# A change to a kernel

A Trainium2 kernel in Tile for eight cores. Each change is traced through the code before it is run; then its result is given, and at the end why.

## The inputs

From the reference program:

~~~python
D_MODEL = 1024
BATCH = 1
SEQ = 1024
DEPTH = 1
GRID_W = 64
Q_BLOCK = 128
ROPE_THETA = 10000.0
EPS = 1e-6
MLA_HEADS = 8
MLA_NOPE_DIM = 64
MLA_ROPE_DIM = 32
MLA_V_DIM = 64
Q_LORA_RANK = 256
KV_LORA_RANK = 128
GQA_HEADS = 8
GQA_KV_HEADS = 2
GQA_HEAD_DIM = 64
IN_COLS = (Q_LORA_RANK, KV_LORA_RANK, MLA_ROPE_DIM,
           GQA_HEADS * GQA_HEAD_DIM, GQA_KV_HEADS * GQA_HEAD_DIM, GQA_KV_HEADS * GQA_HEAD_DIM)
D_IN = sum(IN_COLS)
MLA_OUT = MLA_HEADS * MLA_V_DIM
GQA_OUT = GQA_HEADS * GQA_HEAD_DIM
D_MIX = MLA_OUT + GQA_OUT
D_FF = 2816
N_MOD = 9
kernel_name = "hybrid_mla_gqa_macaron_adaln_encoder"
_drawn_inputs = setup_float32
def setup_float32(seed: int = 0) -> dict:
    key = jax.random.key(0)
    ks = jax.random.split(key, 24)
    D, L = D_MODEL, DEPTH
    def w(k, shape, fan_in, mult=1.0):
        return jax.random.normal(k, shape, jnp.float32) * (fan_in ** -0.5) * mult
    def gain(k, shape):
        return 1.0 + 0.02 * jax.random.normal(k, shape, jnp.float32)
    return {
        "x": jax.random.normal(ks[0], (BATCH, SEQ, D), jnp.float32),
        "c": jax.random.normal(ks[1], (BATCH, D), jnp.float32),
        "w_ada": w(ks[2], (L, D, N_MOD * D), D, 0.5),
        "b_ada": 0.02 * jax.random.normal(ks[3], (L, N_MOD * D), jnp.float32),
        "g_ffn1": gain(ks[4], (L, D)),
        "w1_gu": w(ks[5], (L, D, 2 * D_FF), D),
        "w1_down": w(ks[6], (L, D_FF, D), D_FF),
        "g_mix": gain(ks[7], (L, D)),
        "w_in": w(ks[8], (L, D, D_IN), D),
        "g_q_lat": gain(ks[9], (L, Q_LORA_RANK)),
        "w_uq": w(ks[10], (L, Q_LORA_RANK, MLA_HEADS * (MLA_NOPE_DIM + MLA_ROPE_DIM)), Q_LORA_RANK),
        "g_kv_lat": gain(ks[11], (L, KV_LORA_RANK)),
        "w_ukv": w(ks[12], (L, KV_LORA_RANK, MLA_HEADS * (MLA_NOPE_DIM + MLA_V_DIM)), KV_LORA_RANK),
        "g_qhead": gain(ks[13], (L, GQA_HEAD_DIM)),
        "g_khead": gain(ks[14], (L, GQA_HEAD_DIM)),
        "g_out_mla": gain(ks[15], (L, MLA_OUT)),
        "g_out_gqa": gain(ks[16], (L, GQA_OUT)),
        "w_out": w(ks[17], (L, D_MIX, D), D_MIX),
        "g_ffn2": gain(ks[18], (L, D)),
        "w2_gu": w(ks[19], (L, D, 2 * D_FF), D),
        "w2_down": w(ks[20], (L, D_FF, D), D_FF),
        "g_final": gain(ks[21], (D,)),
    }
def setup_float32(seed=0):
    import zlib
    import numpy as np
    out = dict(_drawn_inputs(seed))
    spreads = {}
    factors = {'g_ffn1': 8.0,
     'g_mix': 8.0,
     'g_q_lat': 8.0,
     'g_kv_lat': 8.0,
     'g_qhead': 8.0,
     'g_khead': 8.0,
     'g_out_mla': 64.0,
     'g_out_gqa': 64.0,
     'g_ffn2': 22.379,
     'g_final': 7.561}
    for name, (base, spread) in spreads.items():
        noise = np.random.default_rng([zlib.crc32(name.encode()), seed]).standard_normal(out[name].shape)
        drawn = base * np.exp(spread * noise) if base else spread * noise
        out[name] = __import__('jax').numpy.asarray(drawn.astype(out[name].dtype))
    for name, factor in factors.items():
        out[name] = (out[name] * factor).astype(out[name].dtype)
    return out
def setup_inputs():
    return {k: jnp.asarray(v).astype(jnp.bfloat16) for k, v in setup_float32(0).items()}
~~~

## The kernel

This version passes the check below. Parts that the changes do not touch are left out, as marked.

~~~python
import numpy as np
import ml_dtypes
import concourse.bass as bass
import concourse.tile as tile
from concourse import mybir
from concourse.libnrt import PhysicalAddress, logical_to_physical_core_id, get_dma_mask_from_physical
BF = mybir.dt.bfloat16
F32 = mybir.dt.float32
HF = mybir.dt.float16
I32 = mybir.dt.int32
AF = mybir.ActivationFunctionType
ALU = mybir.AluOpType
AX = mybir.AxisListType
POOL = mybir.EngineType.Pool
GROUPS = [list(range(8))]
EPS = 1e-6
CORES = ("core_a", "core_b", "hbm")
HALF = 1408
def input_shard_spec():
    return {
        "x": (None, ("core_a", "core_b"), None),
        "c": (None, CORES),
        "w_ada": (None, CORES, None),
        "w1_down": (None, "hbm", None),
    }
def _peer(arm, r):
    phys = logical_to_physical_core_id(arm.logical - arm.logical % 8 + r, arm.node_id_4)
    pa = PhysicalAddress.from_phys(phys, arm.node_id_4)
    return dict(pid=pa.pnc, routing_id=pa.rid, dma_engine_mask=get_dma_mask_from_physical(arm.pa.phys, phys))
def _rope_table():
    pos = np.arange(1024)
    row, col = (pos // 64).astype(np.float32), (pos % 64).astype(np.float32)
    def angles(dim):
        ad = dim // 2
        inv = 10000.0 ** (-(np.arange(ad // 2, dtype=np.float32) * 2.0 / ad))
        return row[:, None] * inv[None], col[:, None] * inv[None]
    parts = []
    for dim in (64, 32):
        ar, ac = angles(dim)
        parts.append(np.concatenate([np.cos(ar), np.cos(ar), np.cos(ac), np.cos(ac)], 1))
        parts.append(np.concatenate([-np.sin(ar), np.sin(ar), -np.sin(ac), np.sin(ac)], 1))
    return np.concatenate(parts, 1).astype(np.float32)
def kernel(tc, ins, outs):
    nc = tc.nc
    V, S, G, PE = nc.vector, nc.scalar, nc.gpsimd, nc.tensor
# ... lines 46 to 49 left out
    with root:
        root.enter_context(tc.manual_schedule(engines={POOL, mybir.EngineType.SP}))
        def pool(name, bufs=1, **kw):
            return root.enter_context(tc.sbuf_pool(name=name, bufs=bufs, **kw))
        per = pool("per")
        ring = pool("ring", bufs=11)
        def wtile(name):
            return ring.tile([128, 4096], BF, name=name, tag="w")
        ident = per.tile([128, 128], BF, name="ident")
        identh = per.tile([128, 128], HF, name="identh")
        identf = per.tile([128, 128], F32, name="identf")
        onesh = per.tile([128, 128], HF, name="onesh")
        onesb = per.tile([128, 1], BF, name="onesb")
        rows2 = per.tile([32, 128], BF, name="rows2")
        rows = per.tile([128, 128], BF, name="rows")
        vecT = per.tile([128, 107], F32, name="vecT")
        modT = per.tile([128, 72], F32, name="modT")
        gt1 = per.tile([128, 8], F32, name="gt1")
        gt2 = per.tile([128, 8], F32, name="gt2")
        Am = per.tile([128, 8], F32, name="Am")
        A2 = per.tile([128, 8], F32, name="A2")
        A1 = per.tile([128, 8], F32, name="A1")
        qgT = [per.tile([128, 4, 128], HF, name=f"qgT{q}") for q in range(2)]
        qmT = [per.tile([128, 4, 128], HF, name=f"qmT{q}") for q in range(2)]
        rope = per.tile([128, 192], F32, name="rope")
        gq = per.tile([128, 64], BF, name="gq")
        gk = per.tile([128, 64], BF, name="gk")
        gfin = per.tile([128, 1024], BF, name="gfin")
        x1T = per.tile([128, 8, 128], F32, name="x1T")
        hT = per.tile([128, 8, 128], HF, name="hT")
        Rs = per.tile([128, 128], HF, name="Rs")
        oT = per.tile([128, 8, 128], HF, name="oT")
        x2T = per.tile([128, 8, 128], F32, name="x2T")
        act2a = per.tile([128, 4, 128], HF, name="act2a")
        w_reg = per.tile([128, 9216], BF, name="w_reg")
        wada = w_reg[:, :9216]
        w_out = w_reg[:, :8192].rearrange("p (k f) -> p k f", k=8)
        wsrc = per.tile([128, 512], BF, name="wsrc")
        w_uq = per.tile([128, 2, 768], BF, name="w_uq")
        w_uk = per.tile([128, 8, 128], BF, name="w_uk")
        w_ukv = per.tile([128, 8, 2, 64], BF, name="w_ukv")
        kT_m = per.tile([128, 8, 8, 128], HF, name="kT_m")
        v_m = per.tile([128, 8, 8, 65], BF, name="v_m")
        kT_g = per.tile([128, 8, 2, 128], HF, name="kT_g")
        v_g = per.tile([128, 8, 2, 65], BF, name="v_g")
        mg1 = per.tile([128, 8, 16], F32, name="mg1")
        mg2 = per.tile([128, 8, 24], F32, name="mg2")
        mg3 = per.tile([128, 8, 32], F32, name="mg3")
# ... lines 98 to 100 left out
        hneg = per.tile([128, 8], F32, name="hneg")
        V.memset(hneg[:], -0.5)
        def rpow(out, v, n, part=slice(None)):
            G.tensor_tensor(out, v, hneg[part, :n], op=ALU.pow)
        def allgather(pairs, stream, pre=None):
            dsts = [d for d, _ in pairs]
            with tc.collective(replica_groups=GROUPS, shared_outs=dsts, sems=len(pairs), stream=stream) as cc:
                if pre is not None:
                    pre()
                incs = []
                for s, (dst, src) in zip(cc.sems, pairs):
                    pat = "R p f -> S p R f" if len(src.shape) == 2 else "R p a f -> S p R a f"
                    incs.append(cc.remote_dma_broadcast_einops(dst, src, remote_sem=s, repeat=pat))
                for s, inc, dst in zip(cc.sems, incs, dsts):
                    cc.wait_inc(s, inc, acquire=[dst])
        early_cm = tc.sbuf_pool(name="early", bufs=1)
        early = early_cm.__enter__()
        cT = early.tile([128, 1], BF, name="cT")
        xT = early.tile([128, 8, 128], BF, name="xT")
        yrecv = early.tile([128, 8, 128], HF, name="yrecv")
        xp = early.tile([128, 1024], BF, name="xp")
        xo = early.tile([128, 1024], BF, name="xo")
        V.memset(wsrc[:], 0.0)
        warm_act = small.tile([128, 1], F32, name="warm_act")
# ... lines 125 to 130 left out
        nc.sync.dma_start(out=xp[:], in_=ins["x"][0, bass.ds((1 - par) * 128, 128), :])
        def load_rows(eng, t, lo, n, ap):
            eng.dma_start(out=t[lo:lo + n, :], in_=ap.rearrange("(r p) -> r p", p=128))
        G.dma_start(out=ident[:], in_=ident_d[:, :])
        load_rows(G, rows, 0, 72, ins["b_ada"][0, :])
# ... lines 136 to 139 left out
        def load_w1(lst, nm, base, i, gate=False):
            t = wtile(f"w1{nm}{i}")[:].rearrange("p (k f) -> p k f", k=8)[:, :, :g1w[i]]
            if gate:
                G.memset(t[0:1, 0, 0:1], 0.0)
            nc.sync.dma_start(out=t, in_=ins["w1_gu"][0, :, bass.ds(par * HALF + (base + g1o[i]), g1w[i])].rearrange("(k p) f -> p k f", p=128))
            lst.append(t)
        load_w1(wa1, "a", 0, 0)
        def loads_2():
# ... lines 148 to 159 left out
            for i in range(3):
                n = min(4, 11 - 4 * i)
                t = wtile(f"w1d{i}")[:].rearrange("p (k f) -> p k f", k=4)[:, :n, :]
                nc.sync.dma_start(out=t, in_=ins["w1_down"][0, i * 512:i * 512 + n * 128, :].rearrange("(k p) f -> p k f", p=128))
                wd1.append(t)
            for i in range(3):
                n = min(3, 8 - 3 * i)
                t = wtile(f"win{i}")[:, :n * 1184].rearrange("p (k f) -> p k f", k=n)
                win_dma.append((t, ins["w_in"][0, i * 384:i * 384 + n * 128, :].rearrange("(k p) f -> p k f", p=128)))
                w_in.extend(t[:, k, :] for k in range(n))
            for t, src in win_dma[:2]:
                nc.sync.dma_start(out=t, in_=src)
            nc.sync.dma_start(out=w_ukv[:], in_=ins["w_ukv"][0].rearrange("p (h a f) -> p h a f", h=8, a=2))
            nc.sync.dma_start(out=gfin[0:1, :], in_=ins["g_final"][:].unsqueeze(0))
            nc.sync.dma_start(out=rope[:], in_=rope_d[bass.ds(pid * 128, 128), :])
            nc.sync.dma_start(out=gq[:], in_=ins["g_qhead"][0:1, :].to_broadcast([128, 64]))
            nc.sync.dma_start(out=gk[:], in_=ins["g_khead"][0:1, :].to_broadcast([128, 64]))
        def loads_3():
            t, src = win_dma[2]
            G.memset(wada[0:1, 5120:5121], 0.0)
            nc.sync.dma_start(out=wada[:, 5120:9216], in_=ins["w_ada"][0, :, 5120:9216])
            nc.sync.dma_start(out=t, in_=src)
            nc.sync.dma_start(out=w_uq[:], in_=ins["w_uq"][0].rearrange("(k p) f -> p k f", p=128))
# ... lines 183 to 187 left out
        def bank(p, dt=F32, name="bk"):
            return p.tile([128, 512] if dt == F32 else [128, 1024], dt, name=name, tag="bk")
        cth = small.tile([128, 1], F32, name="cth")
        cact = small.tile([128, 1], F32, name="cact")
        chl = small.tile([128, 2], BF, name="chl")
        chalf = small.tile([128, 1], F32, name="chalf")
# ... lines 194 to 198 left out
        def ada(lo, n, gath, stream, ps=None):
            ps = ps if ps is not None else bank(ps1)
            for m in range(n):
                PE.matmul(ps[:, 2 * m:2 * m + 2], lhsT=wada[:, (lo + m) * 128:(lo + m + 1) * 128], rhs=chl[:], start=True, stop=True)
            mp = small.tile([128, 32], F32, name="mp", tag="mp")
            V.tensor_reduce(mp[:, :n], ps[:, :2 * n].rearrange("p (m s) -> p m s", s=2), axis=AX.X, op=ALU.add)
            if stream is None:
                return mp[:, :n]
            return lambda: allgather([(gath[:], mp[:, :n])], stream)
        def mods(lo, n, gath):
            V.tensor_reduce(modT[:, lo:lo + n], gath[:].rearrange("p r m -> p m r"), axis=AX.X, op=ALU.add)
            V.tensor_tensor(modT[:, lo:lo + n], modT[:, lo:lo + n], vecT[:, lo:lo + n], op=ALU.add)
        def warm(n, ps=None):
            ps = ps if ps is not None else bank(ps1)
            for _ in range(n):
                PE.matmul(ps[:], lhsT=wsrc[:, 0:128], rhs=wsrc[:], start=True, stop=True)
# ... lines 215 to 217 left out
        ssx = small.tile([128, 3], F32, name="ssx")
        vsx = small.tile([128, 2], F32, name="vsx")
        rsx = small.tile([128, 2], F32, name="rsx")
        junk = early.tile([128, 1024], F32, name="junk")
        junk2 = early.tile([128, 512], F32, name="junk2")
# ... lines 223 to 230 left out
        V.scalar_tensor_tensor(vsx[:, 0:1], ssx[:, 0:1], EPS, ssx[:, 2:3], op0=ALU.add, op1=ALU.add)
        rpow(rsx[:], vsx[:], 2)
        warm(8)
        mods(0, 16, mg1)
        V.scalar_tensor_tensor(A1[:], modT[:, 8:16], 1.0, vecT[:, 72:80], op0=ALU.add, op1=ALU.mult)
        dgx = early.tile([128, 2, 128], HF, name="dgx")
# ... lines 237 to 247 left out
        h1T = early.tile([128, 8, 256], HF, name="h1T")
# ... lines 249 to 256 left out
        act1 = early.tile([128, 11, 256], HF, name="act1")
        def glu(ps, dst):
            th = tmp.tile([128, 256], F32, name="th", tag="th")
            u = tmp.tile([128, 256], F32, name="u", tag="u")
            S.activation(th[:], ps[:, 0:256], AF.Tanh, scale=0.5)
            V.scalar_tensor_tensor(u[:], th[:], 1.0, ps[:, 0:256], op0=ALU.add, op1=ALU.mult)
            V.scalar_tensor_tensor(dst, u[:], 1.0 / 32, ps[:, 256:512], op0=ALU.mult, op1=ALU.mult)
        def up1(ps, wt, o, cc_):
            for k in range(8):
                PE.matmul(ps[:, o:o + 256], lhsT=wt[:, k, cc_ * 128:(cc_ + 1) * 128], rhs=h1T[:, k, :], start=(k == 0), stop=(k == 7))
# ... lines 267 to 298 left out
        ysend = early.tile([128, 8, 128], HF, name="ysend")
        order = tc.manual_schedule(engines={mybir.EngineType.PE})
        order.__enter__()
        def down1(j, lo, ps, o, start, stop):
            for k in range(11):
                PE.matmul(ps[:, o:o + 128], lhsT=wd1[k // 4][:, k % 4, j * 128:(j + 1) * 128], rhs=act1[:, k, lo:lo + 128], start=(start and k == 0), stop=(stop and k == 10))
        for qs in ((0, 1), (2,), (3,)):
            pd = {q: bank(ps1) for q in qs}
# ... lines 307 to 324 left out
        class NormT:
            def __init__(self, ss, xs, A, sh, xa, dst):
                self.ss, self.xs, self.A, self.sh, self.xa, self.dst = ss, xs, A, sh, xa, dst
                self.t = {}
            def square(self, j):
                t = self.t[j] = sq.tile([128, 128], BF, name="sqt", tag="sqt")
                S.activation(t[:], self.xs[:, j, :], AF.Square, scale=1.0 / 32)
            def scale(self, j, E):
                if E is S:
                    S.activation(self.xa[:, j, 0:128], self.xs[:, j, :], AF.Copy, scale=self.A[:, j:j + 1])
                else:
                    E.tensor_scalar(self.xa[:, j, 0:128], self.xs[:, j, :], self.A[:, j:j + 1], None, op0=ALU.mult)
            def stat(self, j):
                PE.matmul(self.ss[:, 0:1], lhsT=self.t[j][:], rhs=onesb[:], start=(j == 0), stop=(j == 7))
            def rstd(self, between=None):
                vs = small.tile([128, 2], F32, name="vs", tag="vs")
                V.tensor_scalar(vs[:, 0:1], self.ss[:, 0:1], EPS, None, op0=ALU.add)
                rpow(vs[:, 1:2], vs[:, 0:1], 1)
                if between is not None:
                    between()
                self.dg = small.tile([128, 128], HF, name="dg", tag="dg")
                V.tensor_scalar(self.dg[:], identh[:], vs[:, 1:2], None, op0=ALU.mult)
            def spread(self, R):
                PE.matmul(R[:, :128], lhsT=onesh[:], rhs=self.dg[:], start=True, stop=True)
                V.tensor_copy(Rs[:], R[:, :128])
            def apply(self):
                for lo, n_ in ((0, 2), (2, 3), (5, 3)):
                    V.tensor_tensor(self.dst[:, lo:lo + n_, :], self.xa[:, lo:lo + n_, 0:128], Rs[:].unsqueeze(1).to_broadcast([128, n_, 128]), op=ALU.mult)
                    for j in range(lo, lo + n_):
                        if j % 2:
                            V.tensor_scalar(self.dst[:, j, :], self.dst[:, j, :], self.sh[:, j:j + 1], None, op0=ALU.add)
                        else:
                            S.activation(self.dst[:, j, :], self.dst[:, j, :], AF.Identity, bias=self.sh[:, j:j + 1])
# ... lines 358 to 361 left out
        def own1(j):
            b, o = slot[j]
            down1(j, 128, own[b], o, o == 0, False)
        def add1(b, js):
            n_ = 128 * len(js)
            PE.matmul(own[b][:, :n_], lhsT=identh[:], rhs=yrecv[:, js[0]:js[0] + len(js), :], start=False, stop=True)
            for j in js:
                V.scalar_tensor_tensor(x1T[:, j, :], own[b][:, slot[j][1]:slot[j][1] + 128], gt1[:, j:j + 1], xT[:, j, :], op0=ALU.mult, op1=ALU.add)
                n1.square(j)
            for j in js:
                n1.scale(j, V)
# ... lines 373 to 392 left out
        for i in range(6):
            n = min(512, 2816 - 512 * i)
            for lst, base, nm in ((wa2, 0, "a"), (wb2, 2816, "b")):
                w2q.append((lst, f"w2{nm}{i}", n, ins["w2_gu"][0, :, base + i * 512:base + i * 512 + n].rearrange("(k p) f -> p k f", p=128)))
        def load_w2(n_tiles, gate=False, parts=None):
            for _ in range(n_tiles):
                if parts == (1,):
                    t, src = half
                else:
                    lst, nm, n, src = w2q.pop(0)
                    t = wtile(nm)[:].rearrange("p (k f) -> p k f", k=8)[:, :, :n]
                    lst.append(t)
                    half[:] = t, src
                if gate:
                    G.memset(t[0:1, 4 if parts else 0, 0:1], 0.0)
                    gate = False
                if parts is None:
                    nc.sync.dma_start(out=t, in_=src)
                for p_ in parts or ():
                    nc.sync.dma_start(out=t[:, 4 * p_:4 * p_ + 4, :], in_=src[:, 4 * p_:4 * p_ + 4, :])
        half = []
        def loads_4():
            G.memset(w_out[0:1, 0, 0:1], 0.0)
            nc.sync.dma_start(out=w_out, in_=ins["w_out"][0].rearrange("(k p) f -> p k f", p=128))
            load_w2(1, parts=(1,))
            load_w2(len(w2q))
            for i in range(6):
                n = min(4, 22 - 4 * i)
                t = wtile(f"w2d{i}")[:].rearrange("p (k f) -> p k f", k=4)[:, :n, :]
                nc.sync.dma_start(out=t, in_=ins["w2_down"][0, i * 512:i * 512 + n * 128, :].rearrange("(k p) f -> p k f", p=128))
                wd2.append(t)
        load_w2(1)
        load_w2(1)
        mid_cm = tc.sbuf_pool(name="mid", bufs=1, reuse_waits="tile")
        mid = mid_cm.__enter__()
        GCq = mid.tile([128, 64], HF, name="GCq")
        GSq = mid.tile([128, 64], HF, name="GSq")
        GCk = mid.tile([128, 64], F32, name="GCk")
        GSk = mid.tile([128, 64], F32, name="GSk")
        def halves(ap, w):
            return ap.rearrange("p (b s w) -> p b s w", b=2, s=2)
        def table(gc, gs, g):
            V.tensor_tensor(gc[:], rope[:, 0:64], g[:], op=ALU.mult)
            for s_ in range(2):
                V.tensor_tensor(halves(gs[:], 16)[:, :, s_, :], halves(rope[:, 64:128], 16)[:, :, s_, :], halves(g[:], 16)[:, :, 1 - s_, :], op=ALU.mult)
        vsg = mid.tile([128, 2, 65], BF, name="vsg")
        ksg = mid.tile([64, 2, 128], HF, name="ksg")
        vsm = mid.tile([128, 8, 65], BF, name="vsm")
        ksm = mid.tile([96, 8, 128], HF, name="ksm")
        kpe = mid.tile([128, 128], HF, name="kpe")
        mBg = mid.tile([128, 136], HF, name="mBg")
        mBm = mid.tile([128, 136], HF, name="mBm")
        qgn = mid.tile([128, 8, 64], HF, name="qgn")
        qmn = mid.tile([128, 800], HF, name="qmn")
        sj = mid.tile([128, 256], BF, name="sj")
        ada3 = []
        psa = bank(ps1)
        def n1_between():
            table(GCk, GSk, gk)
            ada3.append(ada(40, 32, mg3, None, psa))
        n1.rstd(n1_between)
        warm(2, wb1_)
# ... lines 455 to 467 left out
        def rope_sum(E, t1, t2, src, H, D, C, Sn):
            w = D // 4
            E.tensor_tensor(t1, src, C.unsqueeze(1).to_broadcast([128, H, D]), op=ALU.mult)
            def v5(ap, s_):
                return ap.rearrange("p h (b s w) -> p h b s w", b=2, s=2)[:, :, :, s_, :]
            for s_ in range(2):
                sn = Sn.rearrange("p (b s w) -> p b s w", b=2, s=2)[:, :, s_, :].unsqueeze(1).to_broadcast([128, H, 2, w])
                E.tensor_tensor(v5(t2, s_), v5(src, 1 - s_), sn, op=ALU.mult)
            return t1, t2
        def f32t(nm, H, D, tag=None, dt=F32):
            if tag is not None:
                return mid.tile([128, H * D], dt, name=nm, tag=tag)[:].rearrange("p (h d) -> p h d", h=H)
            return mid.tile([128, H, D], dt, name=nm)[:]
        C32, S32 = rope[:, 128:160], rope[:, 160:192]
        ssk = mid.tile([128, 2], F32, name="ssk")
        rsk = mid.tile([128, 2], F32, name="rsk")
        ssq = mid.tile([128, 8], F32, name="ssq")
        rsq = mid.tile([128, 8], F32, name="rsq")
        pzk, pzq, pzl, pzu, pzr = [bank(ps1) for _ in range(5)]
        def zmm(*cols):
            for k in range(8):
                for ps, lo, n in cols:
                    PE.matmul(ps[:, :n], lhsT=hT[:, k, :], rhs=w_in[k][:, lo:lo + n], start=(k == 0), stop=(k == 7))
        zmm((pzk, 928, 256))
        zmm((pzq, 416, 256))
# ... lines 493 to 500 left out
        V.tensor_scalar(ssk[:], ssk[:], EPS, None, op0=ALU.add)
        rpow(rsk[:], ssk[:], 2)
        tk1, tk2 = rope_sum(V, f32t("tk1", 2, 64), f32t("tk2", 2, 64), zk2, 2, 64, GCk[:], GSk[:])
        V.tensor_tensor(tk1, tk1, tk2, op=ALU.add)
        kn = mid.tile([128, 2, 64], HF, name="kn")
# ... lines 506 to 509 left out
        def q_copy(q):
            hh = slice(q * 4, q * 4 + 4)
            S.activation(qsq[q], qv3[q], AF.Square, scale=0.125)
            S.copy(zq2[:, hh, :], qv3[q])
        zl2 = mid.tile([128, 128], HF, name="zl2")
        zu2 = mid.tile([128, 256], HF, name="zu2")
        zp2 = f32t("zp2", 1, 32)
        ssl = mid.tile([128, 2], F32, name="ssl")
        rsl = mid.tile([128, 2], F32, name="rsl")
# ... lines 519 to 523 left out
        def q_stat(q):
            hh = slice(q * 4, q * 4 + 4)
            V.tensor_reduce(ssq[:, hh], qsq[q], axis=AX.X, op=ALU.add)
            V.tensor_scalar(ssq[:, hh], ssq[:, hh], EPS, None, op0=ALU.add)
        def q_rs(q):
            hh = slice(q * 4, q * 4 + 4)
            rpow(rsq[:, hh], ssq[:, hh], 4)
        def q_rot(q):
            hh = slice(q * 4, q * 4 + 4)
            rope_sum(V, t1[:, hh, :], t2[:, hh, :], zq2[:, hh, :], 4, 64, GCq[:], GSq[:])
            V.tensor_tensor(t1[:, hh, :], t1[:, hh, :], t2[:, hh, :], op=ALU.add)
# ... lines 535 to 542 left out
        for s_, dst, src in ((1, kT_g[0:64], ksg[:]), (2, v_g[:], vsg[:])):
            kvg_inc.append(kvg.remote_dma_broadcast_einops(dst, src, remote_sem=kvg.sems[s_], repeat="R p a f -> S p R a f"))
        load_w2(1, True)
        load_w2(1, parts=(0,))
# ... lines 547 to 553 left out
        dgl = mid.tile([128, 2, 128], HF, name="dgl")
        kvT = mid.tile([128, 128], HF, name="kvT")
        qlT = mid.tile([128, 2, 128], HF, name="qlT")
        qflat = qgn[:].rearrange("p h d -> p (h d)")
        psts = [bank(ps1, HF)]
        def q_half(q):
            hh = slice(q * 4, q * 4 + 4)
            V.tensor_tensor(qgn[:, hh, :], t1[:, hh, :], rsq[:, hh].unsqueeze(2).to_broadcast([128, 4, 64]), op=ALU.mult)
            for h in range(4):
                o = (q * 4 + h) * 64
                w_ = 64 if h == 3 else 128
                PE.transpose(psts[q][:w_, h * 128:(h + 1) * 128], qflat[:, o:o + w_], identh[:])
        def q_evac(E, lo, n):
            q = lo // 4
            E(qgT[q][0:64, lo % 4:lo % 4 + n, :], psts[q][0:64, (lo % 4) * 128:(lo % 4 + n) * 128].rearrange("p (h t) -> p h t", h=n))
        gql = mid.tile([128, 2], F32, name="gql")
        S.activation(sj[:], pzu[:, :256], AF.Square, scale=1.0 / 16, accum_out=ssl[:, 1:2])
        S.copy(zu2[:], pzu[:, :256])
        G.tensor_scalar(ssl[:, 0:1], ssl[:, 0:1], EPS, None, op0=ALU.add)
        rpow(rsl[:, 0:1], ssl[:, 0:1], 1)
        q_half(0)
        q_stat(1)
# ... lines 576 to 582 left out
        G.tensor_scalar(ssl[:, 1:2], ssl[:, 1:2], EPS, None, op0=ALU.add)
        rpow(rsl[:, 1:2], ssl[:, 1:2], 1)
        G.tensor_tensor(dgl[:, 1, :], identh[:], rsl[:, 1:2].to_broadcast([128, 128]), op=ALU.mult)
        def lat_kv(pl):
            PE.matmul(pl[:, 0:128], lhsT=zl2[:], rhs=dgl[:, 0, :], start=True, stop=True)
            S.activation(kvT[:], pl[:, 0:128], AF.Copy, scale=vecT[:, 106:107])
        def q_half1(ps):
            psts.append(ps)
            q_half(1)
        def lat_q(pl):
            for k in range(2):
                PE.matmul(pl[:, k * 128:128 + k * 128], lhsT=zu2[:, k * 128:(k + 1) * 128], rhs=dgl[:, 1, :], start=True, stop=True)
            for k in range(2):
                S.activation(qlT[:, k, :], pl[:, k * 128:128 + k * 128], AF.Copy, scale=gql[:, k:k + 1])
        ps1_cm.__exit__(None, None, None)
        osbs = [mid.tile([128, 512], HF, name=f"osb{g}", tag=f"ta{g + 1}") for g in (0, 1)]
        ssos = [mid.tile([128, 3], F32, name=f"sso{g}") for g in (0, 1)]
        with tc.sbuf_pool(name="ptp", bufs=3) as ptp, tc.psum_pool(name="pS", bufs=2, reuse_waits="tile") as pS, tc.psum_pool(name="pT", bufs=2, reuse_waits="tile") as pT, \
                tc.psum_pool(name="pO", bufs=1, reuse_waits="tile") as pO:
            def heads():
                for h in range(8):
                    kv = h // 4
                    yield dict(h=h, K=128, row=64, qT=qgT[h // 4][:, h % 4, :], mB=(mBg, mBm)[h % 2], kT=lambda lo, n, kv=kv: kT_g[:, lo:lo + n, kv, :],
                               v=lambda kt, kv=kv: v_g[:, kt, kv, :], scale=1.0, oc=4, gcol=100)
                for h in range(8):
                    yield dict(h=h, K=128, row=96, qT=qmT[h // 4][:, h % 4, :], mB=(mBg, mBm)[h % 2], kT=lambda lo, n, h=h: kT_m[:, lo:lo + n, h, :],
                               v=lambda kt, h=h: v_m[:, kt, h, :], scale=1.0, oc=0, gcol=96)
            def score_mm(d):
                h, K = d["h"], d["K"]
                ps = d["s"] = pS.tile([128, 1024], F32, name="s", tag="s")
                for q in range(2):
                    PE.matmul(ps[:, q * 512:(q + 1) * 512], lhsT=d["qT"][0:K, :], rhs=d["kT"](q * 4, 4), start=True, stop=True)
            def smax(d):
                V.tensor_reduce(d["mB"][:, d["row"] + d["h"]:d["row"] + d["h"] + 1], d["s"][:], axis=AX.X, op=ALU.max)
            def rowmax(d):
                pm = d["pm"] = d["s"][:, 0:128]
                PE.matmul(pm, lhsT=d["mB"][:, d["h"]:d["h"] + 128], rhs=identh[:], start=True, stop=True)
            def rowcopy(d):
                row = d["row"]
                S.copy(d["qT"][row:row + 1, :], d["pm"][row:row + 1, :])
            def scoresT(d, q):
                if q == 0:
                    d["pt"] = ptp.tile([128, 8, 128], BF, name="pt", tag="pt")
                st = d["st"] = pT.tile([128, 4, 128], F32, name="st", tag="st")
                for i in range(4):
                    PE.matmul(st[:, i, :], lhsT=d["kT"](q * 4 + i, 1).rearrange("p o t -> p (o t)"), rhs=d["qT"][0:d["K"], :], start=True, stop=True)
            def expo(d, q):
                S.activation(d["pt"][:, q * 4:q * 4 + 4, :], d["st"][:], AF.Exp)
            state = {}
            def values(d):
                h = d["h"]
                if h % 4 == 0:
                    state["o"] = pO.tile([128, 4, 65], F32, name="o", tag="o")
                o = d["o"] = state["o"]
                for kt in range(8):
                    PE.matmul(o[:, h % 4, :], lhsT=d["pt"][:, kt, :], rhs=d["v"](kt), start=(kt == 0), stop=(kt == 7))
            def finish(d, lo, n, col):
                o = d["o"]
                rc = small.tile([128, 4], F32, name="rc", tag="rc")
                V.reciprocal(rc[:, 0:n], o[:, lo:lo + n, 64])
                c0 = ((d["h"] // 4) * 4 + lo) * 64
                V.tensor_tensor(d["osb"][:, c0:c0 + n * 64].rearrange("p (h d) -> p h d", h=n), o[:, lo:lo + n, 0:64], rc[:, 0:n].unsqueeze(2).to_broadcast([128, n, 64]), op=ALU.mult)
                if n == 1:
                    V.scalar_tensor_tensor(sj[:, 0:64], d["osb"][:, c0:c0 + 64], 1.0 / 512, d["osb"][:, c0:c0 + 64], op0=ALU.mult, op1=ALU.mult, accum_out=d["sso"][:, col:col + 1])
                    return None
                return lambda: S.activation(sj[:, 0:n * 64], d["osb"][:, c0:c0 + n * 64], AF.Square, scale=512 ** -0.5, accum_out=d["sso"][:, col:col + 1])
            def norm_o(d, E):
                vso = small.tile([128, 2], F32, name="vso", tag="vso")
# ... lines 651 to 653 left out
                else:
                    G.tensor_tensor(vso[:, 0:1], d["sso"][:, 0:1], d["sso"][:, 1:2], op=ALU.add)
                    G.tensor_scalar(vso[:, 0:1], vso[:, 0:1], EPS, None, op0=ALU.add)
                rpow(vso[:, 1:2], vso[:, 0:1], 1)
                dgo = small.tile([128, 128], HF, name="dgo", tag="dgo")
                if E is V:
# ... lines 660 to 664 left out
            def transpose_o(d, cs, pools, defer=False):
                pos = []
                for q, c_ in enumerate(cs):
                    if q < len(pools):
                        pos.append(pools[q]())
                    PE.matmul(pos[q % len(pools)][:, q // len(pools), :], lhsT=d["osb"][:, c_ * 128:(c_ + 1) * 128], rhs=d["dgo"][:], start=True, stop=True)
                for q, c_ in enumerate(cs):
# ... lines 672 to 674 left out
                    else:
                        def on_v(po=po, c_=c_):
                            V.tensor_scalar(oT[:, d["oc"] + c_, :], po, vecT[:, d["gcol"] + c_:d["gcol"] + c_ + 1], None, op0=ALU.mult)
                        late_v.append(on_v) if defer else on_v()
            def opm():
                return pO.tile([128, 4, 128], F32, name="ot", tag="pm")
            def transpose_q(q):
                pst = pO.tile([128, 1024], HF, name="qt", tag="pm")
                for h in range(4):
                    o = (q * 4 + h) * 96
                    PE.transpose(pst[:, h * 128:(h + 1) * 128], qmn[:, o:o + 128], identh[:])
                def ev(E, b):
                    E(qmT[q][0:96, b:b + 2, :], pst[0:96, b * 128:b * 128 + 256].rearrange("p (h t) -> p h t", h=2))
                ev(S.copy, 0)
                late_v.append(lambda: ev(V.tensor_copy, 2))
            def mla_k(q):
                psK = pT.tile([128, 512], F32, name="psK", tag="st")
                for h in range(4):
                    PE.matmul(psK[:, h * 128:(h + 1) * 128], lhsT=w_uk[:, q * 4 + h, :], rhs=kvT[:], start=True, stop=False)
                    PE.matmul(psK[:, h * 128:(h + 1) * 128], lhsT=kpe[:], rhs=identh[:], start=False, stop=True)
                S.copy(ksm[:, q * 4:q * 4 + 4, :], psK[0:96, :].rearrange("p (h t) -> p h t", h=4))
            def mla_v():
                psV = pT.tile([128, 512], F32, name="psV", tag="st")
                PE.matmul(psV[:], lhsT=kvT[:], rhs=w_ukv[:, :, 1, :], start=True, stop=True)
                S.copy(vsm[:, :, 0:64], psV[:].rearrange("p (h d) -> p h d", h=8))
            qmv = qmn[:, :768].rearrange("p (h d) -> p h d", h=8)
            qp2 = f32t("qp2", 8, 32)
            tqs = [f32t("tq1", 8, 32, "pa"), f32t("tq2", 8, 32, "pb")]
            def mla_q(q):
                psq = pO.tile([128, 512], F32, name="psq", tag="pm")
                for k in range(2):
                    PE.matmul(psq[:, :384], lhsT=qlT[:, k, :], rhs=w_uq[:, k, q * 384:(q + 1) * 384], start=(k == 0), stop=(k == 1))
                src = psq[:, :384].rearrange("p (h d) -> p h d", h=4)
                S.copy(qmv[:, q * 4:q * 4 + 4, 0:64], src[:, :, 0:64])
                late_v.append(lambda: V.tensor_copy(qp2[:, q * 4:q * 4 + 4, :], src[:, :, 64:96]))
            def q_rope(q):
                hh = slice(q * 4, q * 4 + 4)
                tq1, tq2 = rope_sum(G, tqs[0][:, hh, :], tqs[1][:, hh, :], qp2[:, hh, :], 4, 32, C32, S32)
                G.tensor_tensor(qmv[:, hh, 64:96], tq1, tq2, op=ALU.add)
            def kvm_gather():
                pairs = ((kT_m[0:96], ksm[:]), (v_m[:], vsm[:]))
                incs = [kvm.remote_dma_broadcast_einops(dst, src, remote_sem=kvm.sems[s_], repeat="R p a f -> S p R a f") for s_, (dst, src) in enumerate(pairs)]
                for s_, (dst, _) in enumerate(pairs):
                    kvm.wait_inc(kvm.sems[s_], incs[s_], acquire=[dst])
                kvm_cm.__exit__(None, None, None)
            hs = list(heads())
            for d in hs:
                g = d["oc"] // 4
                d["osb"], d["sso"] = osbs[g], ssos[g]
            n = len(hs)
            if True:
                accs = []
                wide = []
                def acc_tile(p, w, nm, tag):
                    t = p.tile([128, w], F32, name=nm, tag=tag)
                    wide.append(t)
                    accs.append(t[:, 0:256].rearrange("p (e t) -> p e t", e=2))
                def proj(b, ks, first):
                    for e in range(2):
                        j = 2 * b + e
                        for n_, k in enumerate(ks):
                            PE.matmul(accs[b][:, e, :], lhsT=w_out[:, k, j * 128:(j + 1) * 128], rhs=oT[:, k, :],
                                      start=(first and e == 0 and n_ == 0), stop=(not first and e == 1 and n_ == len(ks) - 1))
                lat_kv(pT.tile([128, 512], F32, name="pl", tag="st"))
                score_mm(hs[0])
                for t in range(n + 4):
                    pr = hs[t - 2] if 0 <= t - 2 < n else None
                    sqr = None
                    if 4 <= t < n + 3 and (t - 4) % 4 == 3:
                        sqr = finish(hs[t - 4], 0, 4, ((t - 4) % 8) // 4)
                    if t == n + 2:
                        sqr = finish(hs[n - 2], 0, 3, 1)
                    if t == n + 3:
                        sqr = finish(hs[n - 1], 3, 1, 2)
                    if pr:
                        scoresT(pr, 0)
                    if 1 <= t <= n:
                        rowmax(hs[t - 1])
                        rowcopy(hs[t - 1])
                    if pr:
                        expo(pr, 0)
                        scoresT(pr, 1)
                    if t < n:
                        smax(hs[t])
                    while late_v:
                        late_v.pop(0)()
                    if t == 2:
                        q_evac(V.tensor_copy, 4, 4)
                    if t in (4, 5):
                        q_rope(t - 4)
                    if t == 9:
                        mods(40, 32, mg3)
                    if t == 10:
                        V.tensor_scalar(gt2[:], modT[:, 64:72], 8.0, None, op0=ALU.mult)
                        V.scalar_tensor_tensor(A2[:], modT[:, 56:64], 1.0, vecT[:, 88:96], op0=ALU.add, op1=ALU.mult)
                        xa = kT_g[:].rearrange("p r h t -> p r (h t)")
                        V.tensor_copy(xa[:, :, 128:129], sh2.unsqueeze(2))
                    if pr:
                        expo(pr, 1)
                    if t == 1:
                        mla_k(1)
                    if 0 <= t - 3 < n:
                        values(hs[t - 3])
                    if t + 1 < n:
                        score_mm(hs[t + 1])
                    if t == 1:
                        mla_v()
                    if sqr:
                        sqr()
                    if t == 0:
                        mla_k(0)
                    if t == 1:
                        kvm_gather()
                        loads_4()
                        q_half1(pO.tile([128, 1024], HF, name="pq1", tag="pm"))
                        lat_q(pT.tile([128, 512], F32, name="pl2", tag="st"))
                    if t in (3, 4):
                        mla_q(t - 3)
                    if t in (6, 8):
                        transpose_q(t // 2 - 3)
                    if t == 11:
                        norm_o(hs[7], G)
                    if t in (13, 14):
                        transpose_o(hs[7], (2 * t - 26, 2 * t - 25), (opm,), True)
                    if t in (n, n + 1):
                        acc_tile(pS, 1024, "acc", "s")
                        proj(t - n, (4, 5, 6, 7), True)
                    if t == n + 2:
                        for b in (2, 3):
                            acc_tile(pT, 512, "acct", "st")
                            proj(b, (4, 5, 6, 7), True)
                norm_o(hs[15], V)
                for q in range(2):
                    psg = wide[q][:, 512:1024]
                    PE.matmul(psg, lhsT=onesh[0:1, :], rhs=gfin[0:1, q * 512:(q + 1) * 512], start=True, stop=True)
                    S.copy(gfin[:, q * 512:(q + 1) * 512], psg)
                transpose_o(hs[15], (0, 1, 2, 3), (lambda: pO.tile([128, 4, 128], F32, name="ot1", tag="pm"), lambda: pO.tile([128, 2, 128], F32, name="ot2", tag="o")))
                n2 = NormT(pO.tile([128, 512], F32, name="ss2", tag="pm"), x2T, A2, sh2, xa, hT)
                for b in range(4):
                    proj(b, (0, 1, 2, 3), False)
                    for e in range(2):
                        j = 2 * b + e
                        V.scalar_tensor_tensor(x2T[:, j, :], accs[b][:, e, :], gtm[:, j:j + 1], x1T[:, j, :], op0=ALU.mult, op1=ALU.add)
                        n2.square(j)
                        if j in (0, 1):
                            n2.scale(j, S)
                        elif j in (2, 3, 5):
                            n2.scale(j, G)
                for j in (4, 6, 7):
                    n2.scale(j, V)
                def raw(c2, u, k):
                    for b, wl in enumerate((wa2, wb2)):
                        for e in range(2):
                            c = c2 * 2 + e
                            o = b * 512 + e * 129
                            PE.matmul(u[:, o:o + 129], lhsT=wl[c // 4][:, k, (c % 4) * 128:(c % 4 + 1) * 128], rhs=xa[:, k, 0:129],
                                      start=(k == 0 and e == 0), stop=(k == 7 and e == 1))
                def glu_raw(c2, u):
                    uv = u[:].rearrange("p (b w) -> p b w", b=2)[:, :, 0:258].rearrange("p b (e w) -> p b e w", e=2)
                    bb = small.tile([128, 4], F32, name="bb", tag="bb")
                    hb = small.tile([128, 4], F32, name="hb", tag="hb")
                    V.tensor_copy(bb[:].rearrange("p (b e) -> p b e", b=2), uv[:, :, :, 128])
                    V.tensor_scalar(hb[:, 0:2], bb[:, 0:2], 0.5, None, op0=ALU.mult)
                    V.tensor_scalar(hb[:, 2:4], bb[:, 0:2], 1.0 / 32, None, op0=ALU.mult)
                    tt = ptp.tile([128, 4, 128], F32, name=f"tt{c2}", tag="pt")
                    for b in range(2):
                        V.tensor_tensor(tt[:, 2 * b:2 * b + 2, :], uv[:, b, :, 0:128], Rs[:].unsqueeze(1).to_broadcast([128, 2, 128]), op=ALU.mult)
                    th = tmp.tile([128, 256], F32, name="th", tag="th")
                    ga = mid.tile([128, 256], F32, name=f"ga{c2}")
                    gu = tmp.tile([128, 256], F32, name="u", tag="u")
                    for e in range(2):
                        f = slice(e * 128, e * 128 + 128)
                        S.activation(th[:, f], tt[:, e, :], AF.Tanh, scale=0.5, bias=hb[:, e:e + 1])
                        S.activation(ga[:, f], tt[:, e, :], AF.Identity, scale=1.0 / 32, bias=hb[:, 2 + e:3 + e])
                    V.scalar_tensor_tensor(gu[:], th[:], 1.0, ga[:], op0=ALU.add, op1=ALU.mult)
                    for e in range(2):
                        V.scalar_tensor_tensor(act2a[:, 2 * c2 + e, :], tt[:, 2 + e, :], bb[:, 2 + e:3 + e], gu[:, e * 128:e * 128 + 128], op0=ALU.add, op1=ALU.mult)
                u0 = pS.tile([128, 1024], F32, name="u0", tag="s")
                for k in (0, 1, 2, 4, 3, 6):
                    raw(0, u0, k)
                for j in range(8):
                    n2.stat(j)
                for k in (5, 7):
                    raw(0, u0, k)
                n2.rstd()
                u1 = pS.tile([128, 1024], F32, name="u1", tag="s")
                for k in range(8):
                    if k == 3:
                        n2.spread(pO.tile([128, 128], F32, name="R2", tag="o"))
                    raw(1, u1, k)
                n2.apply()
                glu_raw(0, u0)
                glu_raw(1, u1)
        order2.__exit__(None, None, None)
        psA = root.enter_context(tc.psum_pool(name="psA", bufs=4, reuse_waits="tile"))
        psB = root.enter_context(tc.psum_pool(name="psB", bufs=4, reuse_waits="tile"))
        mid_cm.__exit__(None, None, None)
        late = root.enter_context(tc.sbuf_pool(name="late", bufs=1, reuse_waits="tile"))
        act2 = late.tile([128, 18, 128], HF, name="act2")
        for c2 in range(2, 11):
            ps = bank(psA if 6 <= c2 < 10 else psB)
            quad = [(wl[(c2 * 2 + e) // 4][:, :, ((c2 * 2 + e) % 4) * 128:((c2 * 2 + e) % 4 + 1) * 128], o + e * 128)
                    for wl, o in ((wa2, 0), (wb2, 256)) for e in range(2)]
            if c2 == 2:
                for k in range(8):
                    for n_, (wt, o) in enumerate(quad):
                        PE.matmul(ps[:, o:o + 128], lhsT=wt[:, k, :], rhs=hT[:, k, :], start=(k == 0 and n_ == 0), stop=(k == 7 and n_ == 3))
            else:
                for wt, o in quad:
                    for k in range(8):
                        PE.matmul(ps[:, o:o + 128], lhsT=wt[:, k, :], rhs=hT[:, k, :], start=(k == 0), stop=(k == 7))
            glu(ps, act2[:, 2 * c2 - 4:2 * c2 - 2, :].rearrange("p a t -> p (a t)"))
        x3T = late.tile([128, 8, 128], F32, name="x3T")
        ssf = late.tile([128, 5], F32, name="ssf")
        sst = late.tile([128, 1], F32, name="sst")
        ofin = late.tile([128, 1024], BF, name="ofin")
        rsf = late.tile([128, 2], F32, name="rsf")
        G.memset(x3T[:], 0.0)
        toks = (slice(0, 64), slice(64, 128))
        gat = kT_m[:].bitcast(BF).rearrange("p (h s) a t -> p h s (a t)", h=2)
        ov = outs[0][0, :, :].rearrange("(s u h t) f -> h u t s f", s=4, u=2, h=2)
        pxs = {}
        def out_piece(h, j):
            q, e = j // 2, j % 2
            if e == 0:
                pxs[q] = bank(psA, name="px")
            px = pxs[q]
            P = toks[h]
            if j == 7:
                V.tensor_reduce(sst[P], ssf[P, 0:4], axis=AX.X, op=ALU.add)
                V.tensor_scalar(sst[P], sst[P], EPS, None, op0=ALU.add)
            PE.transpose(px[:, e * 128:(e + 1) * 128], x3T[:, j, :], identf[:])
            lo = 0 if q < 3 else e * 128
            if e or q == 3:
                jk = late.tile([128, 256], BF, name="jk", tag="jk")
                S.activation(jk[P, lo:e * 128 + 128], px[P, lo:e * 128 + 128], AF.Square, scale=1.0 / 32, accum_out=ssf[P, q + (q == 3) * e:q + 1 + (q == 3) * e])
            if e:
                gains.append(lambda: V.tensor_tensor(ofin[P, q * 256:(q + 1) * 256], px[P, :256], gfin[P, q * 256:(q + 1) * 256], op=ALU.mult))
        gains = []
        def gain():
            while gains:
                gains.pop(0)()
        def send(h):
            P = toks[h]
            gain()
            G.tensor_tensor(sst[P], sst[P], ssf[P, 4:5], op=ALU.add)
            rpow(rsf[P, h:h + 1], sst[P], 1, P)
            V.tensor_scalar(ofin[P, 0:768], ofin[P, 0:768], rsf[P, h:h + 1], None, op0=ALU.mult)
            S.activation(ofin[P, 768:1024], ofin[P, 768:1024], AF.Copy, scale=rsf[P, h:h + 1])
            with tc.collective(replica_groups=GROUPS, shared_outs=[gat[:, h]], sems=1, stream=f"out{h}") as cc:
                for arm in tc.SwitchCoreId([POOL], n=128):
                    r = arm.logical % 8
                    dst = gat[(r % 2) * 64:(r % 2) * 64 + 64, h, r // 2, :]
                    cc.remote_dma(dst, ofin[P, :], remote_sem=cc.sems[0], **_peer(arm, 0))
                    if r == 0:
                        tot = 0
                        for p in range(8):
                            qp = logical_to_physical_core_id(arm.logical + p, arm.node_id_4)
                            tot += get_dma_mask_from_physical(qp, arm.pa.phys).bit_count()
                        cc.wait_inc(cc.sems[0], tot, acquire=[gat[:, h]])
        def store(h):
            for u in range(2):
                (nc.scalar if h and u else nc.sync).dma_start(out=ov[h, u], in_=gat[u * 64:u * 64 + 64, h])
        for h in range(2):
            T = toks[h]
            pend = {}
            def downs(j, ks):
                if j not in pend:
                    pend[j] = bank(psA if h == 0 and j in (4, 5) else psB)
                for k in ks:
                    PE.matmul(pend[j][:, :64], lhsT=wd2[k // 4][:, k % 4, j * 128:(j + 1) * 128], rhs=(act2a[:, k, T] if k < 4 else act2[:, k - 4, T]), start=(k == 0), stop=(k == 21))
            def close(j):
                V.scalar_tensor_tensor(x3T[:, j, T], pend[j][:, :64], gt2[:, j:j + 1], x2T[:, j, T], op0=ALU.mult, op1=ALU.add)
            if h == 0:
                for ks in (range(16), range(16, 20), range(20, 22)):
                    for j in range(6):
                        downs(j, ks)
                        if ks[0] == 20:
                            close(j)
                todo = {6: (0, 1, 2), 7: (3, 4, 5)}
                lo = 6
            else:
                todo = {j: (j - 1,) for j in range(1, 8)}
                lo = 0
            for j in range(lo, 8):
                downs(j, range(14))
                if j == 0:
                    out_piece(0, 6)
                    out_piece(0, 7)
                    send(0)
                for i in todo.get(j, ()):
                    out_piece(h, i)
                downs(j, range(14, 22))
                close(j)
                gain()
                if h and j == 6:
                    store(0)
        out_piece(1, 7)
        send(1)
        store(1)
        order.__exit__(None, None, None)
~~~

## The check

Each version is built for the chip and then run in the instruction-level simulator with its race detector on. The run must end, and the outputs must be finite and agree with the reference within bounds. A version can fail by a data race, a semaphore race, a deadlock, NaN or inf, wrong values, a read of memory that it has not written, or a refusal by the build. The simulator fills memory that was never written with NaN and refuses most reads of bytes that still belong to an earlier tile. Tile gives a tile its slot at its first write; tiles of one tag take their slots in the order in which the code first writes them, while other ready work may be reordered; a deadlock over slots is found when the kernel is built.

## Change 1, to the kernel above

~~~diff
--- before.py
+++ after.py
@@ -896,7 +896,7 @@
         pxs = {}
         def out_piece(h, j):
             q, e = j // 2, j % 2
-            if e == 0:
+            if e == 0 or q == 3:
                 pxs[q] = bank(psA, name="px")
             px = pxs[q]
             P = toks[h]
@@ -908,8 +908,8 @@
             if e or q == 3:
                 jk = late.tile([128, 256], BF, name="jk", tag="jk")
                 S.activation(jk[P, lo:e * 128 + 128], px[P, lo:e * 128 + 128], AF.Square, scale=1.0 / 32, accum_out=ssf[P, q + (q == 3) * e:q + 1 + (q == 3) * e])
-            if e:
-                gains.append(lambda: V.tensor_tensor(ofin[P, q * 256:(q + 1) * 256], px[P, :256], gfin[P, q * 256:(q + 1) * 256], op=ALU.mult))
+            if e or q == 3:
+                gains.append(lambda: V.tensor_tensor(ofin[P, q * 256 + lo:q * 256 + e * 128 + 128], px[P, lo:e * 128 + 128], gfin[P, q * 256 + lo:q * 256 + e * 128 + 128], op=ALU.mult))
         gains = []
         def gain():
             while gains:
@@ -917,8 +917,7 @@
         def send(h):
             P = toks[h]
             gain()
-            G.tensor_tensor(sst[P], sst[P], ssf[P, 4:5], op=ALU.add)
-            rpow(rsf[P, h:h + 1], sst[P], 1, P)
+            G.tensor_scalar(rsf[P, h:h + 1], sst[P], ssf[P, 4:5], -0.5, op0=ALU.add, op1=ALU.pow)
             V.tensor_scalar(ofin[P, 0:768], ofin[P, 0:768], rsf[P, h:h + 1], None, op0=ALU.mult)
             S.activation(ofin[P, 768:1024], ofin[P, 768:1024], AF.Copy, scale=rsf[P, h:h + 1])
             with tc.collective(replica_groups=GROUPS, shared_outs=[gat[:, h]], sems=1, stream=f"out{h}") as cc:
@@ -957,14 +956,14 @@
                 todo = {j: (j - 1,) for j in range(1, 8)}
                 lo = 0
             for j in range(lo, 8):
-                downs(j, range(14))
+                downs(j, range(19))
                 if j == 0:
                     out_piece(0, 6)
                     out_piece(0, 7)
                     send(0)
                 for i in todo.get(j, ()):
                     out_piece(h, i)
-                downs(j, range(14, 22))
+                downs(j, range(19, 22))
                 close(j)
                 gain()
                 if h and j == 6:
~~~

### Trace

1. The diff, hunk by hunk.
   - Hunk 1: `if e == 0 or q == 3:` gives piece 7 its own `bank(psA, name="px")`, tag "bk", 4 slots.
   - Hunk 2: pieces 6 and 7 each append a gain. Its columns become `q * 256 + lo` to `q * 256 + e * 128 + 128` on `ofin` and `gfin`, and `lo` to `e * 128 + 128` on `px`.
   - Hunk 3: an add into `sst` and a pow through `hneg` become one `G.tensor_scalar` writing `rsf[P, h:h + 1]`.
   - Hunk 4: the split of `downs` around the pieces moves from 14 to 19. It touches `pend[j]`, `wd2`, `act2a` and `act2`.

2. Hunk 1: do the two px tiles of q = 3 receive what is read from them?
   - j = 6: e = 0, `lo = 0 if q < 3 else e * 128` gives 0. The transpose writes `px[:, 0:128]` and the Square reads `px[P, 0:128]`.
   - j = 7: e = 1, lo = 128. The transpose writes `px[:, 128:256]` of the new bank and the Square reads `px[P, 128:256]`.
   - Columns 0:128 of the second bank stay unwritten, so a reader of `:256` would get NaN. The old gain read `px[P, :256]`; the new one reads `px[P, lo:e * 128 + 128]`, which is 128:256. No unwritten column is read.
   - For q < 3, piece e = 1 keeps the bank of e = 0 through `px = pxs[q]` and reads 0:256, both halves written.

3. Does the deferred lambda see the right px? `px`, `P`, `lo`, `e` and `q` are all assigned inside `out_piece`, so each call has its own cells. When `pxs[3]` is overwritten by piece 7, the lambda of piece 6 still holds its own `px`. The `lo = 6` / `lo = 0` further down is the enclosing function's name, and the assignment in `out_piece` shadows it.

4. Can the extra bank close a cycle over psA's four slots? First writes, all by PE under the manual order:
   - A1 to A4: the up-projection for c2 = 6, 7, 8, 9.
   - A5, A6: `pend[4]` and `pend[5]` of h = 0.
   - A7, A8, A9: px q = 0, 1, 2 of h = 0.
   - A10, A11: px of pieces 6 and 7 of h = 0.
   - A12, A13, A14: px q = 0, 1, 2 of h = 1.
   - A15, A16: pieces 6 and 7 of h = 1.

   Each needs the tile four earlier released.
   - A9 needs `close(4)` and A10 needs `close(5)`, both issued in the `range(20, 22)` trip.
   - A11, the new one, needs the gain of h = 0, q = 0. It is appended by piece 1 during j = 6 and run by `gain()` at the end of that trip, before h = 1 starts.
   - A12 needs the gain of q = 1 (piece 3) and A13 that of q = 2 (piece 5); both run at the end of h = 0, j = 7.
   - A14 and A15 need the gains of pieces 6 and 7 of h = 0; the `gain()` in `send(0)` runs both, before j = 4 and j = 7 of h = 1.
   - A16 needs the gain of h = 1 q = 0, run at the end of j = 2.

   Every needed release hangs on V and S work whose inputs PE has already issued. There is no cycle here.

5. PSUM totals: psA and psB remain at 4 banks each, 8 in all, the whole of PSUM. The new tile rotates within psA and adds no bank.

6. Bank conflicts: the transpose of piece 7 used to share a bank with the Square of piece 6 and now writes another. The Square (ScalarE) and gain (VectorE) of one piece read the same bank. The Trainium skill's PSUM page says such pairs collide, reads included, when they overlap. Both access a tracked tile, and Tile serialises same-bank pairs of two engines within a tensor, so the pair is ordered.

7. Hunk 2, coverage of `ofin`. For q = 0, 1, 2 with e = 1 the columns are 0:256, 256:512 and 512:768. For q = 3, e = 0 they are 768:896, and e = 1 gives 896:1024. All 1024 columns are written once per half, and `gfin` and `px` slices have matching widths 256 or 128.

8. Is each gain issued before the scaling in `send`?
   - h = 0: pieces 6 and 7 are both pending when `send(0)` calls `gain()` first.
   - h = 1: piece 6 runs in trip j = 7 and its gain follows `close(7)`; piece 7's gain runs in `send(1)`.
   - Then `S.activation(ofin[P, 768:1024], ...)` reads two regions written by two V instructions. Tile tracks both as read-after-write, so ScalarE waits on the later.

9. `jk` has one slot and a new tile per Square, written by ScalarE alone. Unchanged in use.

10. Hunk 3, values. Before: sst + ssf[4], then power `hneg` = -0.5. Now `op0=ALU.add` with `ssf[P, 4:5]`, then `op1=ALU.pow` with -0.5. The order is (sst + ssf) ** -0.5, the same number. EPS is already in `sst` from piece 7's `V.tensor_scalar`.

11. Are the inputs ready? `sst[P]` is reduced from `ssf[P, 0:4]` at j = 7. Column 3 comes from piece 6's Square: `q + (q == 3) * e` = 3. Column 4 comes from piece 7: 3 + 1 = 4. Both are accumulator outputs issued before `send`, and the Pool operation depends on S and V through tracked tiles. Nobody reads the updated `sst` afterwards: `rsf` is the only thing the scaling uses, and it is written directly.

12. Legality on GPSIMD. All operands are fp32 in SBUF, and none is PSUM. A pointer scalar on Pool `tensor_scalar` already occurs in `n2.scale(j, G)`, and Pool executes `ALU.pow` in `rpow`. A pointer scalar beside an immediate is two scalars of fp32, and an immediate is fp32. The page on scalar operands is about VectorE; the Trainium skill does not say that Pool's scalar form admits pow, nor that it does not. This is the one open point of operand form, and nothing printed contradicts it. Partitions 0:64 or 64:128 agree over the three operands.

13. Removing one Pool instruction also removes a Pool-to-Pool hand-over through `sst`, so no wait is orphaned. The collective follows on Pool as before, and its sender reads `ofin[P, :]` after V and S.

14. Hunk 4. Do k = 14 to 18 exist before use? `act2` chunk k - 4 = 10 to 14 comes from c2 = 7 (chunks 10, 11), c2 = 8 (12, 13) and c2 = 9 (14, 15), all issued earlier. `wd2[k // 4]` reaches index 4, with k % 4 up to 2, a full tile of n = 4. `downs(j, range(16, 20))` of h = 0 already used it.
    - Each chain is 0 to 18, then 19 to 21, 22 matmuls, start at k = 0 and stop at 21.
    - Transposes between the two parts write psA, while `pend[6]`, `pend[7]` and all h = 1 chains lie in psB, so no start flag clears an open sum.

15. Do the pieces still find their x3T? Middle trip h = 1, j = 4: piece 3 reads `x3T[:, 3, :]`, completed by `close(3)` at the end of trip 3. At j = 0, pieces 6 and 7 of h = 0 read chunks closed in h = 0; rows 64:128 of those chunks hold the memset zeros, and h = 1's `close(6)` comes later. No PE instruction waits on a later one.

16. Weighing. No slot cycle, uncovered column, unwritten PSUM byte or broken accumulation appears. The riskiest access is piece 7's read from the half-written new bank, closed by `px[P, lo:e * 128 + 128]`. The residual doubt is the builder's acceptance of the two-scalar Pool pow. The forecast is that the version passes.

Verdict before the run: it passes the check (chance of passing: 88 in 100).

### Result

The version was refused by the build.

~~~text
AssertionError: tensor_scalar on nc.gpsimd: op0=add and op1=pow must each be one of bypass, add, subtract, mult, max, min, is_equal, is_gt, is_ge, is_le, is_lt, the Pool engine's TENSOR_SCALAR op set (neuron-cc: NCC_IXCG966 "Instruction engine check failed (Pool)"; a bit-vector op pair is a Vector-engine-only form there, NCC_IBIR766). not_equal and the bit-vector ops run on nc.vector.tensor_scalar; divide, pow, mod and abs_max on neither engine's tensor_scalar
~~~

## Trying a fix

The message rejects op1=pow: Pool's TENSOR_SCALAR set runs from bypass and add to the comparisons, and pow is absent; op0=add is in it. The line is `G.tensor_scalar(rsf[P, h:h + 1], sst[P], ssf[P, 4:5], -0.5, op0=ALU.add, op1=ALU.pow)`, set by the third hunk; step 12 left this point open. The message also excludes pow from VectorE's tensor_scalar, so moving the line cannot help. A repair can supply (sst + ssf[4]) ** -0.5 with pow in a tensor_tensor, the form that `rpow` uses with `hneg` at -0.5. The add therefore stands alone again, before `rpow`. No other printed tensor_scalar uses pow, and the other three hunks stay.

~~~diff
--- before.py
+++ after.py
@@ -918,5 +918,6 @@
             P = toks[h]
             gain()
-            G.tensor_scalar(rsf[P, h:h + 1], sst[P], ssf[P, 4:5], -0.5, op0=ALU.add, op1=ALU.pow)
+            G.tensor_tensor(sst[P], sst[P], ssf[P, 4:5], op=ALU.add)
+            rpow(rsf[P, h:h + 1], sst[P], 1, P)
             V.tensor_scalar(ofin[P, 0:768], ofin[P, 0:768], rsf[P, h:h + 1], None, op0=ALU.mult)
             S.activation(ofin[P, 768:1024], ofin[P, 768:1024], AF.Copy, scale=rsf[P, h:h + 1])
~~~

Both Pool operations are tensor_tensor forms that the passing kernel already built at this place, on the same partitions and tiles, so the refusal goes. No tile or byte is added. What the refusal may have hidden is the eleventh psA tile of the tail, the split gains and the boundary at 19. The psA releases all come from work issued before each first write, and each gain reads only written columns, so a pass is likely. Chance of passing: 93 in 100.

The patched version passed the check.

The run confirms that `op1=ALU.pow` in the Pool `tensor_scalar` was the refusal and that the first, second and fourth hunks pass together with the two restored lines; the patched version was not run on a chip. No run tests any of those hunks alone. The patch cures the fault for the check and orders nothing beyond the kernel before the change. It gives up the third hunk, the single Pool instruction that left `sst` unchanged.

## Why change 1 failed

The rule comes from the build's message: both operators of one Pool `tensor_scalar` must be on its list, and a single one off the list refuses the instruction. The assertion checks the form of the instruction, so no order of events, slot or semaphore enters into it. Before the change these lines were protected because the power was taken by `tensor_tensor` in `rpow`, a form that this message does not restrict.

On a chip. The build refuses this version, so no program exists and nothing reaches a chip.

The trace in hindsight. Step 12 went wrong. It argued that "Pool executes `ALU.pow` in `rpow`" and that a pointer scalar already occurs in `n2.scale(j, G)`, and so treated the new form as legal. Those are two different instructions: `rpow` is a `tensor_tensor`, and `n2.scale` is a `tensor_scalar` with `op0=ALU.mult`. The step called this the one open point, yet "nothing printed contradicts it" closed it on the absence of a rule.

The printed code gave a hint. The kernel keeps a whole tile of -0.5 and a helper to raise to that power, while its printed Pool `tensor_scalar` calls, such as `G.tensor_scalar(ssl[:, 0:1], ssl[:, 0:1], EPS, None, op0=ALU.add)`, only add or multiply. An author with an immediate pow at hand would hardly need `hneg`.

Step 10's arithmetic and step 11's order hold, but come after legality. Step 16 named the Pool pow only as a residual doubt, though it was the new instruction form in the diff. Its other findings, no slot cycle and no unwritten byte read, agree with the pass of the patched version. Two details elsewhere are misplaced without harm. In step 4, A14 is first written by piece 4 in trip j = 5 of h = 1, not j = 4, and `send(0)` at j = 0 still precedes it. In step 15, the zeros lie in token columns 64:128 of `x3T` and become rows only in the transposed `px`. Step 2 also names the wrong failure for a reader of `:256`: every psA slot has held an earlier tile by then, so the simulator would refuse the read of columns 0:128 as an earlier tile's bytes, and would not return NaN. Its conclusion holds, since the new gain does not read them.

To carry over. When a change writes or alters a `tensor_scalar`, check each of its operators against that instruction on that engine; `pow` accepted in a Pool `tensor_tensor` does not show that `tensor_scalar` takes it.
